# A change to a kernel

A Trainium2 kernel in raw Bass. Each change is traced through the code before it is run; then its result is given, and at the end why.

## The inputs

From the reference program:

~~~python
D_MODEL = 1024
BATCH = 1
SEQ = 256
DEPTH = 2
N_EVEN = (DEPTH + 1) // 2
N_ODD = DEPTH // 2
D_PLE = 256
D_FF = 2816
EPS = 1e-6
N_NORMS = 5
NEG_BIG = -1e30
F_MIN = 1e-6
LB_MAX = 0.999
A_HEADS = 8
A_HEAD_DIM = 64
A_WIDTH = A_HEADS * A_HEAD_DIM
A_CHUNK = 128
B_HEADS = 4
B_KEY_DIM = 128
B_VAL_DIM = 128
B_KW = B_HEADS * B_KEY_DIM
B_VW = B_HEADS * B_VAL_DIM
B_CHUNK = 64
EVEN_IN = 2 * A_WIDTH + 2 * B_KW + 2 * B_VW
EVEN_OUT = A_WIDTH + B_VW
C_HEADS = 8
C_NOPE = 128
C_ROPE = 64
C_V = 128
C_QK = C_NOPE + C_ROPE
Q_LORA = 384
KV_LORA = 256
ODD_IN = Q_LORA + KV_LORA + C_ROPE
ATTN_BLOCK = 128
ROPE_THETA = 10000.0
ATTN_SCALE = C_QK ** -0.5
DEPTH_2 = 1
ATTN_HEADS = 6
ATTN_HEAD_DIM = 64
ATTN_WIDTH = ATTN_HEADS * ATTN_HEAD_DIM
MOBA_BLOCK = 256
MOBA_TOPK = 3
MOBA_QUERY_CHUNK = 64
SSD_HEADS = 6
SSD_HEAD_DIM = 64
SSD_WIDTH = SSD_HEADS * SSD_HEAD_DIM
SSD_GROUPS = 2
SSD_STATE = 128
SSD_CONV = 4
SSD_CHUNK = 128
XBC_WIDTH = SSD_WIDTH + 2 * SSD_GROUPS * SSD_STATE
def setup_inputs(seed=0):
    out = dict(first_inputs(seed))
    for name, value in second_inputs(seed + 1).items():
        if name != "x":
            out[name + "_2"] = value
    return out
def setup_inputs(seed=0):
    import zlib
    import numpy as np
    out = dict(_drawn_inputs(seed))
    spreads = {}
    factors = {'gmlp_v_norm': 8.0,
     'gmlp_b_s': 8.0,
     'hgrn_out_norm': 8.0,
     'mla_q_a_norm': 8.0,
     'mla_kv_a_norm': 8.0,
     'mla_q_norm': 8.0,
     'mla_k_norm': 8.0,
     'conv_b_2': 7.12,
     'd_skip_2': 23.657,
     'ssd_norm_2': 15.111,
     'norm_ffn_2': 2.918,
     'norm_mix_2': 3.086,
     'dt_bias_2': 2.812,
     'a_log_2': 3.428,
     'pool_scale_2': 8.0}
    for name, (base, spread) in spreads.items():
        noise = np.random.default_rng([zlib.crc32(name.encode()), seed]).standard_normal(out[name].shape)
        drawn = base * np.exp(spread * noise) if base else spread * noise
        out[name] = __import__('jax').numpy.asarray(drawn.astype(out[name].dtype))
    for name, factor in factors.items():
        out[name] = (out[name] * factor).astype(out[name].dtype)
    return out
~~~

## The kernel

This version passes the check below. Parts that the changes do not touch are left out, as marked.

~~~python
import math
from contextlib import ExitStack
import concourse.bass as bass
from concourse import mybir
class Steps:
    def __init__(self, sem, names, calls=1):
        self.sem, self.names, self.calls, self.said = sem, names, calls, 0
    def after(self, name, call=0):
        return call * len(self.names) + self.names.index(name) + 1
    def done(self, instruction, name, call=0):
        self.said += 1
        assert self.said == self.after(name, call), (name, self.names[(self.said - 1) % len(self.names)])
        instruction.then_inc(self.sem, 1)
def build_block(nc, io, out):
# ... lines 15 to 48 left out
    with ExitStack() as stack:
# ... lines 50 to 64 left out
        xn = sb("xn", [P, TT, D])
# ... lines 66 to 97 left out
        lb = sb("lb", [P, 3, 4])
        with ExitStack() as lower:
            arena_r = lower.enter_context(nc.sbuf_tensor("arena_r", [P, 20552], f32r))
        spare_h = arena_r[:, SPARE:SPARE + 2 * SLOT].rearrange("p (u n) -> p u n", u=2)
        spare_l = arena_r[:, SPARE + 2 * SLOT:SPARE + 4 * SLOT].rearrange("p (u n) -> p u n", u=2)
        arena = sb("arena", [P, 20552])
        ps = stack.enter_context(nc.psum_tensor("ps", [P, 8, 512], f32))
        def bank(b, w=512):
            return ps[:, b, 0:w]
        raw_loaded = [sem(f"raw_loaded{r}") for r in range(RING)]
        first_loaded = [sem(f"first_loaded{j}") for j in range(2)]
        first_high = sem("first_high")
        first_low = sem("first_low")
        high_ready = sem("high_ready")
        split_ready = sem("split_ready")
        weights_used = sem("weights_used")
        x_loaded = sem("x_loaded")
        params_loaded = sem("params_loaded")
        gains_rows_loaded = sem("gains_rows_loaded")
        rows_loaded = sem("rows_loaded")
        ident_ready = sem("ident_ready")
        consts_ready = sem("consts_ready")
        cols_turned = sem("cols_turned")
        cols_ready = sem("cols_ready")
        x_ready = sem("x_ready")
        half_ready = sem("half_ready")
        r_steps = sem("r_steps")
        sq_ready = sem("sq_ready")
        rstd_ready = sem("rstd_ready")
        rows_ready = sem("rows_ready")
        turned = sem("turned")
        cols_high = sem("cols_high")
        cols_low = sem("cols_low")
        pair_high = sem("pair_high")
        column_high = sem("column_high")
        pair_low = sem("pair_low")
        silu_ready = sem("silu_ready")
        prod_ready = sem("prod_ready")
        prod_turned = sem("prod_turned")
        blocks_ready = sem("blocks_ready")
        blocks_out = sem("blocks_out")
        blocks_moved = sem("blocks_moved")
        prod_high = sem("prod_high")
        prod_low = sem("prod_low")
        gain_loaded = sem("gain_loaded")
        stored = sem("stored")
        lb_steps = sem("lb_steps")
        sum_loaded = [sem(f"sum_loaded{j}") for j in range(2)]
        sum_ready, sum_high, sum_low = sem("sum_ready"), sem("sum_high"), sem("sum_low")
        last_sum_ready = sem("last_sum_ready")
        sums_used = sem("sums_used")
        mix_diag, mix_row, mix_ready = sem("mix_diag"), sem("mix_row"), sem("mix_ready")
        mix_taken, mix_high, mix_low = sem("mix_taken"), sem("mix_high"), sem("mix_low")
        evicted, combined = sem("evicted"), sem("combined")
        act_chain, dve_chain, pool_chain = sem("act_chain"), sem("dve_chain"), sem("pool_chain")
        class Chain:
            def __init__(self, s):
                self.sem, self.n = s, 0
            def __call__(self, eng, instruction):
                self.n += 1
                instruction.then_inc(self.sem, 1)
                eng.wait_ge(self.sem, self.n)
        act_link, dve_link, pool_link = Chain(act_chain), Chain(dve_chain), Chain(pool_chain)
        def load_slot(sp, n, pieces):
            if n >= RING:
                sp.wait_ge(split_ready, n - RING + 1)
            assert len(pieces) == 2
            for dst, src in pieces:
                sp.dma_start(dst, src).then_inc(raw_loaded[n % RING], 16)
        def loads_through(n):
            return len([m for m in range(n % RING, n + 1, RING) if m not in summed])
        def raw_view(n, k, w):
            return raw[:, n % RING, 0:k * w].rearrange("p (k n) -> p k n", k=k)
        width = [SLOT] * total
        for s, name in enumerate(PLAN):
            if name == "mla":
                width[base[s] + 2] = 8 * 192
                for j in (3, 6, 7, 8):
                    width[base[s] + j] = 3 * 384
            if name == "hybrid":
                for j in range(2):
                    width[base[s] + 2 + j] = 4 * 384
                    width[base[s] + 4 + j] = 4 * 262
        PAIRS = (5,)
        ORDER, waiting, c = [], [], 0
        while c < NCH:
            if c in PAIRS:
                ORDER += [("b11", c), ("b21", c), ("b22", c), ("d", waiting.pop(0)), ("sum", c)]
                waiting, c = waiting + [c + 1, c], c + 2
            else:
                ORDER += [("a", c), ("b", c)]
                if len(waiting) > 1:
                    ORDER.append(("d", waiting.pop(0)))
                waiting, c = waiting + [c], c + 1
        LAST_DOWN = [ORDER[-1][1]] + waiting
        ORDER += [("d", w) for w in waiting]
        assert len(ORDER) == FFN_SLOTS
        PLACE = {what: i for i, what in enumerate(ORDER)}
        TURN = [c for kind, c in ORDER if kind == "d"]
        summed = [base[s] + PLACE["sum", g] for s, name in enumerate(PLAN) if name == "ffn" for g in PAIRS]
        spare = {base[s] + u: u for s in range(1, len(PLAN)) if PLAN[s - 1] == "ple" for u in range(2)}
        def high_of(n):
            return spare_h[:, spare[n], :] if n in spare else wh[:, n % RING, :]
        def low_of(n):
            return spare_l[:, spare[n], :] if n in spare else wl[:, n % RING, :]
        def first_part(t, n, j):
            return t[:, n, j * SLOT // 2:(j + 1) * SLOT // 2]
        def split_high(act, n):
            if n < 2:
                act.wait_ge(first_loaded[n], 32)
                nc.scalar.activation(first_part(wh, n, 0), first_part(raw, n, 0), ACT.Copy).then_inc(first_high, 1)
                act.wait_ge(raw_loaded[n], 32)
                nc.scalar.activation(first_part(wh, n, 1), first_part(raw, n, 1), ACT.Copy).then_inc(high_ready, 1)
                return
            if n in summed:
                act.wait_ge(last_sum_ready, summed.index(n) + 1)
            else:
                act.wait_ge(raw_loaded[n % RING], 32 * loads_through(n))
            if n >= RING and n not in spare:
                act.wait_ge(weights_used, n - RING + 1)
            nc.scalar.activation(high_of(n)[:, 0:width[n]], raw[:, n % RING, 0:width[n]], ACT.Copy)\
              .then_inc(high_ready, 1)
        def split_low(dve, n):
            if n < 2:
                for j, (ready, done) in enumerate(((first_high, first_low), (high_ready, split_ready))):
                    dve.wait_ge(ready, n + 1)
                    nc.vector.tensor_tensor(first_part(wl, n, j), first_part(raw, n, j), first_part(wh, n, j).bitcast(f32),
                                            ALU.subtract).then_inc(done, 1)
                return
            dve.wait_ge(high_ready, n + 1)
            nc.vector.tensor_tensor(low_of(n)[:, 0:width[n]], raw[:, n % RING, 0:width[n]],
                                    high_of(n)[:, 0:width[n]].bitcast(f32), ALU.subtract)\
              .then_inc(split_ready, 1)
        class Ahead:
            def __init__(self, split):
                self.split, self.n = split, 0
            def through(self, eng, n):
                while self.n <= min(n, total - 1):
                    self.split(eng, self.n)
                    self.n += 1
            def before(self, eng, n):
                self.through(eng, n + RING - 1)
        act_ahead, dve_ahead = Ahead(split_high), Ahead(split_low)
        def take_slot(pe, n):
            pe.wait_ge(split_ready, n + 1)
        def product(o, xh, xl, a, b, first, last, onto=False):
            nc.tensor.matmul(o, xh, b, start=first, stop=False, skip_group_check=onto)
            nc.tensor.matmul(o, xh, a, start=False, stop=False, skip_group_check=onto)
            return nc.tensor.matmul(o, xl, a, start=False, stop=last, skip_group_check=onto)
        def product_high(o, xh, a, b, first):
            nc.tensor.matmul(o, xh, a, start=first, stop=False)
            nc.tensor.matmul(o, xh, b, start=False, stop=False)
        def product_low(o, xl, a, last):
            return nc.tensor.matmul(o, xl, a, start=False, stop=last)
        def high_by(pe, s, c, banks_n):
            pe.wait_ge(cols_high, bank_base[s][c] + banks_n)
        def by_rows(outs, k, n, kk, w, first, last, off=0, cols_n=None):
            c = cols_n or w
            a, b = wh[:, n % RING, kk * w + off:kk * w + off + c], wl[:, n % RING, kk * w + off:kk * w + off + c]
            for tt in range(TT):
                m = product(outs[tt], hth[:, k, tt * P:(tt + 1) * P], htl[:, k, tt * P:(tt + 1) * P], a, b, first, last)
            return m
        def by_columns(o, k, n, kk, w, off, first, last):
            c = kk * w + off
            a, b = high_of(n)[:, c:c + P], low_of(n)[:, c:c + P]
            nc.tensor.matmul(o, b, hth[:, k, :], start=first, stop=False)
            nc.tensor.matmul(o, a, hth[:, k, :], start=False, stop=False)
# ... lines 265 to 502 left out
        def ffn_load(sp, n, f, w_gate, w_up, w_down):
# ... lines 504 to 520 left out
            for i, (kind, c) in enumerate(ORDER):
# ... lines 522 to 540 left out
                for q, g in enumerate(PAIRS):
                    if i == PAIR_LOADS[g]:
                        sp.wait_ge(weights_used, n + 2)
                        load_far(sp, len(PAIRS) * f + q, g)
        PAIR_LOADS = {g: max(6, PLACE["a", g - 1]) for g in PAIRS}
        def early_low(c, k):
            return TURN.index(c) - 2 > TURN.index(k) + 1
        def gate_banks(c):
            if c == 1:
                return (2, 3)
            return (1, 2) if c - 2 in PAIRS else (0, 1)
        def far(c):
            return c - 1 in PAIRS
# ... lines 554 to 558 left out
        def product_rows(c, tt):
            if far(c):
                return (far_0, far_1)[tt]
            if c in PAIRS:
                return (bank(0), near_1)[tt]
            return bank(gate_banks(c)[tt])
        def row_scale(c, tt):
            return 1.0 if far(c) or (c in PAIRS and tt == 1) else rstd[:, tt:tt + 1]
# ... lines 567 to 576 left out
        def ffn_pe(pe, n, s, f):
# ... lines 578 to 665 left out
            def plain(c, between=None):
                if c - 2 in PAIRS:
                    pe.wait_ge(combined, 5 * (len(PAIRS) * f + PAIRS.index(c - 2)) + 4)
# ... lines 669 to 698 left out
            def pair(c):
                q = len(PAIRS) * f + PAIRS.index(c)
# ... lines 701 to 724 left out
            while c < NCH - 1:
                if c in PAIRS:
# ... lines 727 to 744 left out
                down(w)
            turn_last()
            down(LAST_DOWN[-2])
            down(NCH - 1)
        def ffn_act(act, n, s, f):
            def silu(c, tiles=None):
                for tt in tiles or product_tiles(c):
                    if far(c):
                        act.wait_ge(combined, 5 * pair_of(c - 1) + (4, 3)[tt])
                    elif c in PAIRS:
                        act.wait_ge(prod_ready, f * NCH + TURN.index(c))
                        if tt == 1:
                            act.wait_ge(combined, 5 * pair_of(c) + 5)
                    else:
                        act.wait_ge(weights_used, n + PLACE["b", c] + 1)
                    nc.scalar.activation(silu_g[:, tt, :], product_rows(c, tt)[:, 0:HC], ACT.Silu, scale=row_scale(c, tt)).then_inc(silu_ready, 1)
            def pair_of(c):
                return len(PAIRS) * f + PAIRS.index(c)
            def moves(c):
                return f * (NCH - 1) + TURN.index(c) + 1
            def move_out(c):
                act.wait_ge(blocks_ready, moves(c))
                act.dma_start(bounce[TURN.index(c) % 2], prod_blocks).then_inc(blocks_out, 16)
            def move_in(c):
                act.wait_ge(blocks_out, 16 * moves(c))
                if TURN.index(c) > 1:
                    act.wait_ge(prod_low, f * NCH + TURN.index(c) - 1)
                act.dma_start(moved_home(c).rearrange("p (q c) -> p q c", q=4),
                              bounce[TURN.index(c) % 2].rearrange("(q n) (r c) -> (n r) q c", q=4, r=4)).then_inc(blocks_moved, 16)
            def moved(c):
                act.wait_ge(blocks_moved, 16 * moves(c))
            def high(c):
                moved(c)
                if TURN.index(c) > 1:
                    act.wait_ge(weights_used, n + PLACE["d", TURN[TURN.index(c) - 2]] + 1)
                nc.scalar.activation(prod_tiles(product_home(c)[0]), moved_tiles(c), ACT.Copy).then_inc(prod_high, 1)
            def high_turned(i, b, to):
                act.wait_ge(prod_turned, f + i)
                nc.scalar.activation(to[:, :, :], bank(b).rearrange("p (t k) -> p t k", t=TT), ACT.Copy)\
                  .then_inc(prod_high, 1)
            def mix_high_parts():
                act.wait_ge(mix_ready, f + 1)
                nc.scalar.activation(arena_r[:, MIX_HIGH:MIX_HIGH + 4 * 512], arena[:, MIX:MIX + 4 * 512], ACT.Copy)
                v = arena_r[:, MIX_HIGH + 4 * 512:MIX_HIGH + 5 * 512].rearrange("p (k t) -> p k t", k=4)
                nc.scalar.activation(v, rows_turned[:, 4:KT, P:T], ACT.Copy).then_inc(mix_high, 1)
            def sum_high_of(c, j, high, at):
                act.wait_ge(sum_ready, 3 * pair_of(c) + j)
                nc.scalar.activation(arena_r[:, high:high + SLOT], arena[:, at:at + SLOT], ACT.Copy).then_inc(sum_high, 1)
            def evict(c, j):
                if j == 0:
                    act.wait_ge(weights_used, n + PLACE["b11", c] + 1)
                    nc.scalar.activation(near_1, bank(0), ACT.Copy, scale=rstd[:, 0:1]).then_inc(evicted, 1)
                else:
                    act.wait_ge(sums_used, 3 * pair_of(c) + 2)
                    nc.scalar.activation(far_1, bank(2), ACT.Copy).then_inc(evicted, 1)
            def through(kind, c):
                act_ahead.through(act, n + PLACE[kind, c])
            if after_ple(s):
                norm_tiles_act(act, s, FFN_GAIN[f])
            else:
                norm_act(act, s, FFN_GAIN[f], FFN_BANKS)
            if s + 1 in ple_of:
                ple_fetch(act, ple_of[s + 1])
            act_ahead.through(act, n + 3)
            if s == 0:
                act.wait_ge(cols_turned, 2)
                nc.scalar.activation(cols[:, MIX2:ROWS_A], ps[:, 5, MIX2:ROWS_A], ACT.Copy).then_inc(cols_ready, 1)
                nc.scalar.activation(conv_cols[:, :], ps[:, 5, P:P + ROWS_B], ACT.Copy).then_inc(cols_ready, 1)
                act.wait_ge(lb_steps, 1)
                nc.scalar.activation(lb[:, 1, :], lb[:, 0, :], ACT.Exp).then_inc(lb_steps, 1)
            rms(act, s)
            def next_of(c):
                return TURN[TURN.index(c) + 1]
            silu(0)
            act_ahead.through(act, n + 4)
            move_out(0)
            act_ahead.through(act, n + 5)
            move_in(0)
            silu(1)
            high(0)
            act_ahead.through(act, n + 6)
            move_out(1)
            move_in(1)
            mix_high_parts()
            c = 2
            while c < NCH - 1:
                if c in PAIRS:
                    k = ORDER[PLACE["b22", c] + 1][1]
                    evict(c, 0)
                    high(next_of(k))
                    through("d", k)
                    evict(c, 1)
                    through("sum", c)
                    silu(c + 1)
                    act_ahead.through(act, n + PLACE["sum", c] + 1)
                    move_out(c + 1)
                    silu(c)
                    move_in(c + 1)
                    act_ahead.through(act, n + PLACE["sum", c] + 2)
                    move_out(c)
                    act_ahead.through(act, n + PLACE["sum", c] + 3)
                    if early_low(c, k):
                        high(TURN[TURN.index(c) - 2])
                    move_in(c)
                    c += 2
                    continue
                k = ORDER[PLACE["b", c] + 1][1]
                if c + 1 in PAIRS:
                    sum_high_of(c + 1, 1, HIGH3, SUM3)
                act_ahead.through(act, n + PLACE["a", c] + 3)
                high(next_of(k))
                silu(c)
                if c + 1 in PAIRS:
                    sum_high_of(c + 1, 2, HIGH1, SUM1)
                act_ahead.through(act, n + PLACE["b", c] + 3)
                if c + 1 in PAIRS:
                    sum_high_of(c + 1, 3, HIGH2, SUM2)
                move_out(c)
                act_ahead.through(act, n + PLACE["d", k] + 3)
                move_in(c)
                c += 1
            act_ahead.through(act, n + PLACE["a", c] + 3)
            if len(LAST_DOWN) < 5:
                high(LAST_DOWN[1])
            silu(c)
            for k, after in zip(LAST_DOWN, LAST_DOWN[2:-1]):
                act_ahead.through(act, n + PLACE["d", k] + 2)
                high(after)
            act_ahead.through(act, n + FFN_SLOTS)
            high_turned(1, 2, last_h)
            if s + 1 in ple_of:
                act.wait_ge(prod_low, f * NCH + NCH - 2)
                turn_act(act, s + 1, 0, 2, dst=p_high, banks=(3,))
            act_ahead.before(act, n + FFN_SLOTS - 1)
        def ffn_dve(dve, n, s, f):
            def multiply(c):
                for i, tt in enumerate(product_tiles(c)):
                    dve.wait_ge(silu_ready, TT * (f * NCH + TURN.index(c)) + i + 1)
                    m = nc.vector.scalar_tensor_tensor(out=prod[:, tt, :], in0=product_rows(c, tt)[:, HC:2 * HC], scalar=row_scale(c, tt),
                                                       in1=silu_g[:, tt, :], op0=ALU.mult, op1=ALU.mult)
                m.then_inc(prod_ready, 1)
            def turn_blocks(c):
                dve.wait_ge(prod_ready, f * NCH + TURN.index(c) + 1)
                if TURN.index(c) > 0:
                    dve.wait_ge(blocks_out, 16 * (f * (NCH - 1) + TURN.index(c)))
                nc.vector.transpose(prod_blocks.rearrange("p (r g t) -> p g r t", r=4, g=4),
                                    prod[:, :, :].rearrange("p t (k n r) -> p (t k) r n", k=2, r=4)).then_inc(blocks_ready, 1)
            def low(c):
                h, l = product_home(c)
                dve.wait_ge(prod_high, f * NCH + TURN.index(c) + 1)
                nc.vector.tensor_tensor(prod_tiles(l), moved_tiles(c), prod_tiles(h).bitcast(f32), ALU.subtract).then_inc(prod_low, 1)
            def low_turned(c, b, to, high):
                dve.wait_ge(prod_high, c + (f * NCH + 1))
                nc.vector.tensor_tensor(to[:, :, :], bank(b).rearrange("p (t k) -> p t k", t=TT),
                                        high[:, :, :].bitcast(f32), ALU.subtract).then_inc(prod_low, 1)
            def pair_of(c):
                return len(PAIRS) * f + PAIRS.index(c)
            def row_diagonals():
                rms(dve, s)
                for tt in range(TT):
                    m = nc.vector.tensor_scalar(diag[:, tt, :], ident[:, :], rstd[:, tt:tt + 1], None, ALU.mult)
                m.then_inc(mix_diag, 1)
            def turned_rows():
                dve_link(dve, nc.vector.tensor_tensor(rows_turned, hth[:, :, :].bitcast(f32), htl[:, :, :].bitcast(f32), ALU.add))
            def mix_rows():
                v = rows_turned
                dve.wait_ge(mix_row, f + 1)
                nc.vector.tensor_tensor(v, v, repeated(bank(7, T), 1, KT), ALU.mult).then_inc(mix_taken, 1)
            def mix():
                v = rows_turned
                dve.wait_ge(mix_taken, f + 1)
                a11, a12, a21, a22 = (v[:, 4 * half:4 * half + 4, tt * P:(tt + 1) * P] for tt in range(TT) for half in range(2))
                nc.vector.tensor_tensor(mixed(2), a11, a21, ALU.subtract)
                dve_link(dve, nc.vector.tensor_tensor(mixed(0), a21, a22, ALU.subtract))
                dve_link(dve, nc.vector.tensor_tensor(mixed(1), mixed(0), a11, ALU.subtract))
                nc.vector.tensor_tensor(mixed(3), mixed(1), a12, ALU.add).then_inc(mix_ready, 1)
            def mix_low_parts():
                dve.wait_ge(mix_high, f + 1)
                nc.vector.tensor_tensor(arena_r[:, MIX:MIX + 4 * 512], arena[:, MIX:MIX + 4 * 512],
                                        arena_r[:, MIX_HIGH:MIX_HIGH + 4 * 512].bitcast(f32), ALU.subtract)
                at = MIX_HIGH + 4 * 512
                nc.vector.tensor_tensor(arena_r[:, MIX + 4 * 512:MIX + 5 * 512].rearrange("p (k t) -> p k t", k=4), rows_turned[:, 4:KT, P:T],
                                        arena_r[:, at:at + 512].bitcast(f32).rearrange("p (k t) -> p k t", k=4), ALU.subtract).then_inc(mix_low, 1)
            def raw_of(kind, c):
                p = n + PLACE[kind, c]
                dve.wait_ge(raw_loaded[p % RING], 32 * loads_through(p))
                return raw[:, p % RING, :]
            def sum_of(at):
                return arena[:, at:at + SLOT]
            def far_sum(c):
                q = pair_of(c)
                for loaded in sum_loaded:
                    dve.wait_ge(loaded, 32 * (q + 1))
                nc.vector.tensor_tensor(sum_of(SUM3), sum_of(SUM3), sum_of(SUM1), ALU.add).then_inc(sum_ready, 1)
            def near_sums(c):
                q = pair_of(c)
                w = raw_of("b11", c)
                dve.wait_ge(sum_ready, 3 * q + 1)
                dve.wait_ge(mix_low, f + 1)
                nc.vector.tensor_tensor(sum_of(SUM1), sum_of(SUM1), w, ALU.add).then_inc(sum_ready, 1)
                nc.vector.tensor_tensor(sum_of(SUM2), sum_of(SUM3), w, ALU.add).then_inc(sum_ready, 1)
            def last_sum(c):
                p = n + PLACE["sum", c]
                dve.wait_ge(split_ready, p - RING + 1)
                dve.wait_ge(sum_ready, 3 * pair_of(c) + 3)
                nc.vector.tensor_tensor(raw[:, p % RING, :], sum_of(SUM2), raw_of("b21", c), ALU.add).then_inc(last_sum_ready, 1)
            def sum_low_of(c, j, high, at):
                dve.wait_ge(sum_high, 3 * pair_of(c) + j)
                if j == 1:
                    dve.wait_ge(sum_ready, 3 * pair_of(c) + 3)
                if j == 3:
                    dve.wait_ge(last_sum_ready, pair_of(c) + 1)
                nc.vector.tensor_tensor(arena_r[:, at:at + SLOT], arena[:, at:at + SLOT], arena_r[:, high:high + SLOT].bitcast(f32),
                                        ALU.subtract).then_inc(sum_low, 1)
            def combine(c, j):
                q = 5 * pair_of(c)
                if j == 0:
                    dve.wait_ge(evicted, 2 * pair_of(c) + 2)
                    m = nc.vector.tensor_tensor(far_1, far_1, bank(3), ALU.subtract)
                elif j == 1:
                    dve.wait_ge(sums_used, 3 * pair_of(c) + 3)
                    m = nc.vector.tensor_tensor(near_1, near_1, bank(1), ALU.add)
                elif j == 2:
                    dve.wait_ge(combined, q + 2)
                    m = nc.vector.tensor_tensor(far_1, far_1, near_1, ALU.subtract)
                elif j == 3:
                    dve.wait_ge(weights_used, n + PLACE["b22", c] + 1)
                    m = nc.vector.tensor_tensor(far_0, bank(2), near_1, ALU.subtract)
                else:
                    dve.wait_ge(weights_used, n + PLACE["sum", c] + 1)
                    m = nc.vector.tensor_tensor(near_1, near_1, bank(3), ALU.add)
                m.then_inc(combined, 1)
            def through(kind, c):
                dve_ahead.through(dve, n + PLACE[kind, c])
            if after_ple(s):
                for u in range(2):
                    tile_dve(dve, s, 1, u, FFN_GAIN[f])
            else:
                norm_dve(dve, s, FFN_GAIN[f], FFN_BANKS)
            dve_ahead.through(dve, n + 3)
            if s == 0:
                dve.wait_ge(cols_ready, 3)
                nc.vector.tensor_tensor(lb[:, 0, :], cols[:, LB:LB + 4], cols[:, LB:LB + 4], ALU.subtract).then_inc(lb_steps, 1)
            multiply(0)
            row_diagonals()
            if s == 0:
                dve.wait_ge(lb_steps, 2)
                dve_link(dve, nc.vector.reciprocal(lb[:, 2, :], lb[:, 1, :]))
                dve_link(dve, nc.vector.tensor_tensor(lb[:, 2, :], lb[:, 2, :], lb[:, 1, :], ALU.mult))
                dve_link(dve, nc.vector.tensor_tensor(lb[:, 0, :], lb[:, 2, :], lb[:, 2, :], ALU.subtract))
                dve_link(dve, nc.vector.tensor_scalar(lb[:, 0, :], lb[:, 0, :], 0.0, 0.999, ALU.max, ALU.min))
                dve_link(dve, nc.vector.tensor_scalar(lb[:, 1, :], lb[:, 0, :], -1.0, 1.0, ALU.mult, ALU.add))
            def next_of(c):
                return TURN[TURN.index(c) + 1]
            turn_blocks(0)
            dve_ahead.through(dve, n + 4)
            turned_rows()
            mix_rows()
            dve_ahead.through(dve, n + 5)
            mix()
            multiply(1)
            turn_blocks(1)
            low(0)
            dve_ahead.through(dve, n + 6)
            mix_low_parts()
            c = 2
            while c < NCH - 1:
                if c in PAIRS:
                    k = ORDER[PLACE["b22", c] + 1][1]
                    low(next_of(k))
                    through("d", k)
                    combine(c, 0)
                    through("sum", c)
                    combine(c, 1)
                    combine(c, 2)
                    combine(c, 3)
                    multiply(c + 1)
                    turn_blocks(c + 1)
                    dve_ahead.through(dve, n + PLACE["sum", c] + 1)
                    combine(c, 4)
                    multiply(c)
                    turn_blocks(c)
                    dve_ahead.through(dve, n + PLACE["sum", c] + 3)
                    if early_low(c, k):
                        low(TURN[TURN.index(c) - 2])
                    c += 2
                    continue
                k = ORDER[PLACE["b", c] + 1][1]
                if c + 1 in PAIRS:
                    far_sum(c + 1)
                    near_sums(c + 1)
                else:
                    dve_ahead.through(dve, n + PLACE["a", c] + 3)
                low(next_of(k))
                multiply(c)
                turn_blocks(c)
                if c + 1 in PAIRS:
                    sum_low_of(c + 1, 1, HIGH3, SUM3)
                    dve_ahead.through(dve, n + PLACE["a", c] + 3)
                    sum_low_of(c + 1, 2, HIGH1, SUM1)
                dve_ahead.through(dve, n + PLACE["b", c] + 3)
                if c + 1 in PAIRS:
                    last_sum(c + 1)
                    sum_low_of(c + 1, 3, HIGH2, SUM2)
                dve_ahead.through(dve, n + PLACE["d", k] + 3)
                c += 1
            dve_ahead.through(dve, n + PLACE["a", c] + 3)
            if len(LAST_DOWN) < 5:
                low(LAST_DOWN[1])
            multiply(NCH - 1)
            for k, after in zip(LAST_DOWN, LAST_DOWN[2:-1]):
                dve_ahead.through(dve, n + PLACE["d", k] + 2)
                low(after)
            dve_ahead.through(dve, n + FFN_SLOTS)
            low_turned(NCH - 1, 2, last_l, last_h)
            if s + 1 in ple_of:
                turn_dve(dve, s + 1, 0, 2, dst=p_low, dst_h=p_high, banks=(3,))
            if s != FINAL:
                add_result(dve, s, 0.5 if f < 4 else 1.0)
        rows_turned = arena[:, SUM2:SUM2 + KT * T].rearrange("p (k t) -> p k t", k=KT)
        FFN_BANKS = (2, 3, 4, 6)
        def after_ple(s):
            return s > 0 and PLAN[s - 1:s + 1] == ["ple", "ffn"]
        last_h, last_l = hth[:, KT - 2:KT, :], htl[:, KT - 2:KT, :]
        FFN_GAIN = [GAINS, GAINS + 2 * KT, GAINS + 5 * KT, GAINS + 7 * KT, FFN2]
        fs = {s: PLAN[:s].count("ffn") for s in range(len(PLAN))}
        FINAL = len(PLAN) - 1
        final_ready = sem("final_ready")
        FIN_DVE = Steps(sem("final_dve"), ["sum0", "sum1a", "sum1b"])
        FIN_ACT = Steps(sem("final_act"), ["square0", "square1a", "square1b"])
        FIN_POOL = Steps(sem("final_pool"), ["rstd0", "rstd1"])
        final_sq = arena[:, 1536:1536 + TT * D].rearrange("p (t n) -> p t n", t=TT)
        last_sq = arena[:, 4096:4097]
        ple_gate = Steps(sem("ple_act"), ["sigmoid00", "sigmoid01", "squares00", "squares01",
                                          "sigmoid10", "sigmoid11", "squares10", "squares11"], 2)
        ple_vector = Steps(sem("ple_dve"), ["product00", "product01", "gained00", "gained01",
                                            "product10", "product11", "gained10", "gained11"], 2)
        ple_rstd = Steps(sem("ple_pool"), ["rstd0", "rstd1"], 2)
        p_loaded = sem("p_loaded")
        tile_ready = sem("tile_ready")
        p_rows = arena[:, 0:TT * HC].rearrange("p (t n) -> p t n", t=TT)
        ple_sq = arena[:, 1536:1536 + TT * D].rearrange("p (t n) -> p t n", t=TT)
        gained = arena[:, 5120:5120 + TT * D].rearrange("p (t n) -> p t n", t=TT)
        ple_ms = arena[:, 4096:4096 + 2 * TT]
        ple_warm = arena[:, 4104:4105]
        ple_rs = arena[:, 4100:4100 + TT]
        gain_row = arena[:, 512:512 + D]
        ples = {s: PLAN[:s].count("ple") for s in range(len(PLAN))}
        ple_of = {s: ples[s] for s in range(len(PLAN)) if PLAN[s] == "ple"}
        def ple_fetch(act, l):
            act.dma_start(gain_row[:, :], io["norm_gains"][l, 4:5, :].partition_broadcast(P)).then_inc(gain_loaded, 16)
            act.dma_start(p_rows, io["p"][l, 0].rearrange("(t p) n -> p t n", p=P)).then_inc(p_loaded, 16)
        def ple_load(sp, s, l):
            n = base[s]
            v = io["ple_w_proj"][l].rearrange("(k p) n -> p k n", p=P)
            load_slot(sp, n, [(raw_view(n, 2, D)[:, j:j + 1, :], v[:, j:j + 1, :]) for j in range(2)])
            load_square(sp, n + 1, io["ple_w_gate"][l])
        PLE_BANKS = (4, 6, 5, 7)
        def ple_pe(pe, s, l):
            n = base[s]
            turn_x(pe, s, 0, PLE_BANKS[0])
            turn_x(pe, s, 1, PLE_BANKS[1])
            turned_by(pe, s, 0, 1)
            take_slot(pe, n)
            for tt in range(TT):
                for kk in range(2):
                    for half in range(2):
                        c = kk * D + half * 512
                        m = product(bank(2 * tt + half), p_high[:, kk, tt * P:(tt + 1) * P], p_low[:, kk, tt * P:(tt + 1) * P],
                                    wh[:, n % RING, c:c + 512], wl[:, n % RING, c:c + 512], kk == 0, kk == 1)
                if tt == 0:
                    turn_x(pe, s, 2, PLE_BANKS[2])
                    turn_x(pe, s, 3, PLE_BANKS[3])
            m.then_inc(weights_used, 1)
            turned_by(pe, s, 1, 4)
            def gate_piece(j, kk, half, tt):
                k, at, r = 2 * j + kk, kk * D + half * 512, (n + 1 + j) % RING
                return product(bank(4 + 2 * tt + half), hth[:, k, tt * P:(tt + 1) * P], htl[:, k, tt * P:(tt + 1) * P],
                               wh[:, r, at:at + 512], wl[:, r, at:at + 512], k == 0, k == KT - 1)
            for j in range(2):
                take_slot(pe, n + 1 + j)
                for kk in range(2):
                    for half in range(2):
                        for tt in range(TT):
                            m = gate_piece(j, kk, half, tt)
                m.then_inc(weights_used, 1)
            for tt in range(TT):
                for j in (2, 3):
# ... lines 1133 to 2890 left out
~~~

## The check

Each version is built for the chip and then run in the instruction-level simulator with its race detector on. The run must end, and the outputs must be finite and agree with the reference within bounds. A version can fail by a data race, a semaphore race, a deadlock, NaN or inf, wrong values, a read of memory that it has not written, or a refusal by the build. The simulator fills memory that was never written with NaN and refuses most reads of bytes that still belong to an earlier tile. The race detector takes semaphore waits and drains, with what follows from them, as order. Queue order serves between TensorE's matmuls and transposes, except in the row-tile case below; on another engine it does not order a compute instruction's write after an earlier compute instruction's read, whatever the distance. It also counts as data races, when nothing orders them, two engines on one PSUM bank and 32-partition quadrant, reads included; two matmuls from different row tiles of one tiling mode into one bank and quadrant; and two Pool instructions in which different Q7 cores both read or both write the same 16 partitions, the cores being counted from each operand's start partition. A wait on an engine's compute instruction covers its earlier compute instructions. Most reads of SBUF or PSUM bytes last written under another tensor's name are refused, padding included.

## Change 1, to the kernel above

~~~diff
--- before.py
+++ after.py
@@ -178,7 +178,7 @@
                 for j in range(2):
                     width[base[s] + 2 + j] = 4 * 384
                     width[base[s] + 4 + j] = 4 * 262
-        PAIRS = (5,)
+        PAIRS = (3, 7)
         ORDER, waiting, c = [], [], 0
         while c < NCH:
             if c in PAIRS:
~~~

### Trace

1. The diff has one hunk: `PAIRS = (5,)` becomes `PAIRS = (3, 7)`. It alters `ORDER`, `PLACE`, `TURN`, `LAST_DOWN`, `summed` and `PAIR_LOADS`, the `len(PAIRS) * f` counts, the far and near roles of chunks, the banks of chunks 5 and 9, and every count built on `TURN.index`.

2. Schedule by hand. A bank holds 2·HC = 512 columns, so HC = 256 and NCH = 2816/256 = 11. Chunks 0 and 1 leave waiting [0,1]. c=2 gives d0 and leaves [1,2]. Pair 3 gives d1 and leaves [2,4,3]. c=5 gives d2, c=6 gives d4 and leaves [3,5,6]. Pair 7 gives d3 and leaves [5,6,8,7]. c=9 gives d5, c=10 gives d6 and leaves [8,7,9,10].
 TURN = [0,1,2,4,3,5,6,8,7,9,10] and LAST_DOWN = [6,8,7,9,10].
 Slots: 7·2 + 2·4 + 11 = 33. The old list gives 9·2 + 4 + 11 = 33, so the `FFN_SLOTS` assert holds.

3. Does the earlier first pair find its sums? `PAIR_LOADS[3]` = max(6, PLACE["a",2]=4) = 6 and `PAIR_LOADS[7]` = PLACE["a",6]. `far_sum` waits `32 * (q + 1)` with q = 2f and 2f+1, matching `len(PAIRS) * f + q` in the loader. `sum_ready` advances by 3, `sum_high` by 3, `evicted` by 2 and `combined` by 5 per pair, and the waits use the same multiples. The destinations of `load_far` are in left-out lines. Nothing printed fails here.

4. Now the `high` calls on ACT, as indices in TURN. The old list TURN = [0,1,2,3,4,6,5,7,8,9,10] gives index 0, then 1, 2, 3, 4 for c=2,3,4,5. Here `early_low(5,3)` is 6-2 > 3+1, thus 4 > 4, false. Chunks 7, 8, 9 give 5, 6, 7, the tail gives LAST_DOWN[1] (index 8), then 9. Each occurs once.

5. New list: index 0 before the loop; c=2, k=0: 1; c=3, k=1: 2, and `early_low(3,1)` is 2 > 2, false. c=5, k=2: 3. c=6, k=4: 4. c=7, k=3: `high(next_of(3))` is chunk 5, index 5; `early_low(7,3)` is 8-2=6 > 4+1=5, true, so `high(TURN[6])` is chunk 6.
 At c=9, k=5, `high(next_of(5))` is TURN[6], chunk 6 again. In the tail `if len(LAST_DOWN) < 5` is false, so chunk 8 (index 7) is skipped. The zip gives chunks 7 and 9. DVE `low` has the same structure: chunk 6 twice, chunk 8 never.

6. Could the counts then hang? ACT makes 10 highs plus one `high_turned` = 11 = NCH per call. `move_in(7)`, index 8, wants `prod_low` ≥ 7 and the early low supplies it. `move_in(9)`, index 9, wants 8, and the duplicate low supplies it. Per-call totals agree, so no wait seen in the printed lines goes unsatisfied.

7. What does the second `high(6)` read? `move_in(c)` waits `prod_low` ≥ index-1, which is the low of index-2; this suggests two alternating moved homes, though `moved_home` itself is left out. On that basis `move_in(7)` at index 8 reuses the home of index 6. Within c=7, ACT issues `high(6)`, then `move_in(7)`. At c=9 it issues `high(6)`, whose `moved` waits only `blocks_moved` ≥ 16·(…+7), while the DMA of index 8 brings it to 9·16.

8. Does another ACT wait cover that DMA? Between them come `act_ahead.through` waits on `raw_loaded` and `weights_used`. The printed waits on `blocks_moved` are all in `moved`, and none before this point demands index 8. The Trainium skill's page "DMA: Bandwidth & Descriptors" says the full completion count is what shows the data has landed; issue order on the ACT queue does not. So ACT reads `moved_tiles(6)` against an unordered DMA write. DVE's repeated `low(6)` reads it too.

9. The duplicate also rewrites `product_home(6)` with chunk 7's or mixed data before d6, and d8 gets no high/low split of its own. The early split had already brought `prod_low` to the count for d6, so PE may read it while ACT rewrites it; the PE waits are left out. If all were serialized, wrong values would remain.

10. Weighing: the repeated split of chunk 6 and the missing split of chunk 8 are certain from printed lines. The race detector should meet the unordered read against `move_in(7)` in the first FFN, before outputs are compared. Wrong values are the fallback if homes or hidden waits order it. The forecast is a data race.

Verdict before the run: it fails with a data race (chance of passing: 4 in 100).

### Result

The version failed with a data race.

~~~text
RaceCondition: Single-core race (core 0)
READ(xn) without proper synchronization with prior op WRITE(xn) that updates blocks_moved to 144, but this READ only waited on blocks_moved >= 128. The prior op is SDMA packets on HWDGE queue of Activation (qActDynamicHW) engines 0,1,2,3,4,5,6,7,8,9,10,11,12,13,14,15 (#28 on engine 0).
Prior Instruction I-1300 : ACT DMACopy wait:S[prod_low]>=7 out=[dt.float32@xn_set+1024:[[2048, 128], [128, 4], [1, 128]]] in=[dt.float32@bounce0_set:[[128, 128], [16384, 4], [1, 128]]] queue=qActDynamicHW mode=Copy oob_is_err=True cce_op=AluOpType.bypass single_packet=False ant_dge_precooked=True  update:S[blocks_moved]+=16
Current Instruction I-1306 : ACT Activation wait:S[weights_used]>=22 out=[dt.float32r@p_high_set:[[512, 128], [1, 512]]] in=[dt.float32@xn_set+1024:[[2048, 128], [32, 4], [128, 4], [1, 32]], 0, 1, 0] func=ActivationFunctionType.Copy  update:S[prod_high]++1
~~~

## Trying a fix

Steps 5 and 7 found this fault. I-1300 is `move_in(7)`, index 8, raising `blocks_moved` to 144; I-1306 is the second `high(6)`, waiting `weights_used` >= 22 with only 128 covered. After an early split, chunk 9 must split TURN[`TURN.index(k) + 2`], chunk 8, on ACT and DVE, once `d` of 5 frees the home.

~~~diff
--- before.py
+++ after.py
@@ -546,4 +546,6 @@
         def early_low(c, k):
             return TURN.index(c) - 2 > TURN.index(k) + 1
+        def after_early(k):
+            return any(early_low(g, ORDER[PLACE["b22", g] + 1][1]) and PLACE["d", k] > PLACE["sum", g] for g in PAIRS)
         def gate_banks(c):
             if c == 1:
@@ -853,5 +855,6 @@
                     sum_high_of(c + 1, 1, HIGH3, SUM3)
                 act_ahead.through(act, n + PLACE["a", c] + 3)
-                high(next_of(k))
+                if not after_early(k):
+                    high(next_of(k))
                 silu(c)
                 if c + 1 in PAIRS:
@@ -862,4 +865,6 @@
                 move_out(c)
                 act_ahead.through(act, n + PLACE["d", k] + 3)
+                if after_early(k):
+                    high(TURN[TURN.index(k) + 2])
                 move_in(c)
                 c += 1
@@ -1036,5 +1041,6 @@
                 else:
                     dve_ahead.through(dve, n + PLACE["a", c] + 3)
-                low(next_of(k))
+                if not after_early(k):
+                    low(next_of(k))
                 multiply(c)
                 turn_blocks(c)
@@ -1048,4 +1054,6 @@
                     sum_low_of(c + 1, 3, HIGH2, SUM2)
                 dve_ahead.through(dve, n + PLACE["d", k] + 3)
+                if after_early(k):
+                    low(TURN[TURN.index(k) + 2])
                 c += 1
             dve_ahead.through(dve, n + PLACE["a", c] + 3)
~~~

Indices 0 to 9 of `TURN` are now each split once, in order, on both engines. `high(8)` waits for `d` of chunk 5 and comes before `move_in(9)`, whose `prod_low` count of 8 then includes chunk 8; totals stay at 11. The position after the ahead splits copies the early split in a pair, so a deadlock is unlikely. The remaining risk is in left-out PE and loader lines, which may not allow two pairs with a plain chunk after the second. Chance of passing: 77 in 100.

The patched version passed the check.

The run bears out the second split of chunk 6, made in the place of chunk 8's, as the whole fault that this check could see, with both pairs kept; the patched version was not run on a chip. It cures the fault: each chunk is split once. ACT waits for `d` of chunk 5 before `move_in(9)`, as it did before the patch. The pair branch's `next_of(k)` stays unshifted, so a third pair after an early split could meet the slip again.

## Why change 1 failed

The deciding rule is on the Trainium skill's page "DMA: Bandwidth & Descriptors": only the full completion count shows that a DMA's data has landed, so a smaller count on `blocks_moved` orders no read after a later DMA into the same place. Before the change, `early_low(5, 3)` was 4 > 4, false, and `LAST_DOWN` had four entries, so `next_of(k)` and the tail split each chunk once.

A chip would be harmed (not run): the read can meet a landing DMA, and even in order chunk 8 is never split.

The trace in hindsight. The forecast was right. Step 5 decided it, by finding chunk 6 split twice and chunk 8 never; steps 7 and 8 turned that into the unordered read of the message. Step 6's total of 10 highs plus one `high_turned` holds, and it shows why no count exposed the fault.

Step 7 guessed two alternating homes, since `moved_home` is left out; both instructions at `xn_set+1024` settle this for indices 6 and 8. Step 9 rested on left-out PE waits, and whether the second write of `product_home(6)` comes before `d6` has read it stays open. The patched version keeps both pairs and passes, so the hidden lines that step 3 left open raised no further fault in this check.

To carry over. When a change moves or multiplies special chunks in a generated schedule, list by hand each chunk's split, move and use under every special branch (`early_low`, `len(LAST_DOWN) < 5`), and check that each occurs once; equal total counts can hide a duplicate paired with an omission.
